# A change to a kernel

A Trainium2 kernel in raw Bass. Each change is traced through the code before it is run; then its result is given, and at the end why.

## The inputs

From the reference program:

~~~python
D_MODEL = 1024
BATCH = 1
SEQ = 256
DEPTH = 2
N_A_LAYERS = DEPTH // 2
N_B_LAYERS = DEPTH - N_A_LAYERS
CHUNK = 128
A_EXPAND = 2
A_WIDTH = A_EXPAND * D_MODEL
A_GROUPS = 16
A_GROUP_DIM = A_WIDTH // A_GROUPS
HEAD_DIM = 64
N_Q_HEADS = D_MODEL // HEAD_DIM
N_KV_HEADS = max(1, N_Q_HEADS // 8)
Q_PER_KV = N_Q_HEADS // N_KV_HEADS
B_WIDTH = N_Q_HEADS * HEAD_DIM
KV_WIDTH = N_KV_HEADS * HEAD_DIM
WINDOW = 128
ROPE_THETA = 10000.0
EPS = 1e-5
DEPTH_2 = 1
N_HEADS_NA = 8
N_HEADS_DIL = 8
D_NA = N_HEADS_NA * HEAD_DIM
D_DIL = N_HEADS_DIL * HEAD_DIM
D_MIX = D_NA + D_DIL
GRID_W = 64
NA_ROWS_MAX = 8
NA_COLS = 16
DIL_CONFIGS = ((128, 1), (512, 4), (2048, 16))
Q_BLOCK = 128
PEER_HEADS = 8
PEER_NKEYS = 128
PEER_N = PEER_NKEYS * PEER_NKEYS
PEER_DKEY = 256
PEER_TOPK = 16
PEER_TOKEN_BLOCK = 128
EPS_2 = 1e-6
_drawn_inputs = setup_inputs
def setup_inputs(seed=0):
    out = dict(first_inputs(seed))
    for name, value in second_inputs(seed + 1).items():
        if name != "x":
            out[name + "_2"] = value
    return out
def setup_inputs(seed=0):
    import zlib
    import numpy as np
    out = dict(_drawn_inputs(seed))
    spreads = {}
    factors = {'a_norm_g': 2.884,
     'a_ln_g': 7.664,
     'a_ln_b': 7.675,
     'a_bs': 3.901,
     'kv_norm_g': 5.844,
     'b_kv': 2.689,
     'b_norm_g': 5.599,
     'b_bq': 6.683,
     'b_sinks': 2.951,
     'norm1_g_2': 3.843,
     'na_rpb_2': 2.723,
     'out_norm_na_g_2': 60.495,
     'out_norm_dil_g_2': 57.524,
     'final_g_2': 22.632,
     'norm2_g_2': 15.012}
    for name, (base, spread) in spreads.items():
        noise = np.random.default_rng([zlib.crc32(name.encode()), seed]).standard_normal(out[name].shape)
        drawn = base * np.exp(spread * noise) if base else spread * noise
        out[name] = __import__('jax').numpy.asarray(drawn.astype(out[name].dtype))
    for name, factor in factors.items():
        out[name] = (out[name] * factor).astype(out[name].dtype)
    return out
~~~

## The kernel

This version passes the check below. Parts that the changes do not touch are left out, as marked.

~~~python
from contextlib import ExitStack
import numpy as np
import concourse.bass as bass
from concourse import mybir
F32 = mybir.dt.float32
F32R = mybir.dt.float32r
U32 = mybir.dt.uint32
I32 = mybir.dt.int32
ALU = mybir.AluOpType
ACT = mybir.ActivationFunctionType
AX_X = mybir.AxisListType.X
P = 128
T = 256
NT = T // P
D = 1024
KC = D // P
# ... lines 17 to 26 left out
EPS_A = 1e-5
EPS_B = 1e-6
RING = 4
# ... lines 30 to 45 left out
assert C_WQ % RING == 2 and EARLY % RING == 0 and C_UV % RING == 2
V_AG, V_KG, V_BG, V_BQ, V_BK, V_N1, V_N2 = 0, 8, 16, 24, 32, 33, 41
V_ADAB, V_OG = 49, 49 + NMOD
V_FG = V_OG + 8
NVEC = V_FG + 8
# ... lines 51 to 55 left out
        self.eng, self.sem, self.n = eng, sem, 0
# ... lines 57 to 77 left out
def two_block_kernel(nc, stream, xT, vecs, cI, cB, rows, wsT, adaT, att_bias, skT, spill, out):
    with ExitStack() as ctx:
        def sb(name, shape, dt=F32):
            return ctx.enter_context(nc.sbuf_tensor(name, shape, dt))
        def sem(name):
            return ctx.enter_context(nc.semaphore(name))
        raw = sb("raw", [P, RING, CW])
        WH = sb("WH", [P, RING, CW], F32R)
        WL = sb("WL", [P, RING, CW], F32R)
        X1 = sb("X1", [P, 2, KC, T], F32R)
        X1H, X1L = X1[:, 0], X1[:, 1]
        idio = sb("idio", [P, 2 * P])
        ident, iota = idio[:, 0:P], idio[:, P:2 * P]
        ones = sb("ones", [P, P])
        vec = sb("vec", [P, NVEC])
# ... lines 93 to 106 left out
        def at(name, kib, shape, dt=F32):
            off = int(kib * 1024)
            assert off + int(np.prod(shape[1:])) * 4 <= T * NK * 4, name
            return nc.alloc_sbuf_tensor_at(name, shape, dt, offset=base + off)
        x = at("x", 0, [P, KC, T])
        uR = at("uR", 8, [P, 2, T])
        X2H = at("X2H", 8, [P, KC, T], F32R)
        X2L = at("X2L", 16, [P, KC, T], F32R)
        YH = at("YH", 24, [P, AG, T], F32R)
        YL = at("YL", 40, [P, AG, T], F32R)
# ... lines 117 to 124 stand in the diff
        bsb = at("bsb", 108, [P, AG, P])
        cBt = at("cBt", 116, [P, 9 * P])
        perm, cosT, sinT = cBt[:, 0:P], cBt[:, P:3 * P], cBt[:, 3 * P:5 * P]
        mask = cBt[:, 5 * P:9 * P]
        R = at("R", 120.5, [P, 2, T])
        nm = at("nm", 122.5, [P, T])
        nt = at("nt", 123.5, [P, T])
# ... lines 132 to 177 left out
        rtok = small[:, 112:116]
# ... lines 179 to 182 left out
        mv = small[:, 152:156]
        rstd, st0, st1 = small[:, 156:158], small[:, 158:160], small[:, 160:162]
        st2, fsum = small[:, 162:163], small[:, 164:166]
        ps = ctx.enter_context(nc.psum_tensor("ps", [P, 8, 512], F32))
        gate_l, i1_l, i2_l = ps[:, 2, 0:T], ps[:, 2, T:2 * T], ps[:, 3, 0:T]
        v_second = ps[:, 4, 0:T].rearrange("p (r k) -> p r k", k=TOPK)
        i_second = ps[:, 4, T:2 * T].rearrange("p (r k) -> p r k", k=TOPK)
        place_key = ps[:, 5, 0:T].rearrange("p (r k) -> p r k", k=TOPK)
        first_u = ps[:, 6, 0:T].bitcast(U32).rearrange("p (r k) -> p r k", k=TOPK)
# ... lines 192 to 198 stand in the diff
        dve_link, act_link = sem("dve_link"), sem("act_link")
        sum_ready, psn_ready, m_ready, root_ready, r_ready = (
            sem("sum_ready"), sem("psn_ready"), sem("m_ready"), sem("root_ready"), sem("r_ready"))
        rt_ready, rtok_ready, add_ready = sem("rt_ready"), sem("rtok_ready"), sem("add_ready")
        ones_ready, cb_ready = sem("ones_ready"), sem("cb_ready")
        sq_ready, sacc_done, x_ready, xr_ready = sem("sq_ready"), sem("sacc_done"), sem("x_ready"), sem("xr_ready")
        xg_ready, xh_ready, xl_ready = sem("xg_ready"), sem("xh_ready"), sem("xl_ready")
        yf_ready, yh_ready, yl_ready = sem("yf_ready"), sem("yh_ready"), sem("yl_ready")
        v_out, st_done = sem("v_out"), sem("st_done")
        ln_m, ln_root, xhat_ready = sem("ln_m"), sem("ln_root"), sem("xhat_ready")
# ... lines 209 to 238 left out
        def _(sp):
            def load(c, g=None, group=None, j=0):
                if g is not None or c >= RING:
                    sp.wait_ge(l_done, up(c - RING + 1, g, RING))
                slot = c % RING
                if g is None:
                    sp.dma_start(raw[:, slot, :], stream[c]).then_inc(raw_in[slot], 16)
                else:
                    sp.dma_start(raw[:, slot:slot + 1, :], group[j][:, bass.ds(g, 1), :]).then_inc(raw_in[slot], 16)
            def groups(c, n):
                return stream[c:c + RING * n].rearrange("(g j) p n -> j p g n", j=RING)
# ... lines 250 to 258 stand in the diff
            load(3)
            sp.dma_start(ada[:, 0, :], adaT[0]).then_inc(ada_in[0], 16)
            later = ([(ws[:, :, :], wsT, a_in)], [(lng[:, :, :].rearrange("p g n -> p (g n)"), row(D, AW), a_in)],
                     [(lnb[:, :, :].rearrange("p g n -> p (g n)"), row(D + AW, AW), a_in)],
                     [(bsb[:, :, :].rearrange("p g n -> p (g n)"), row(D + 2 * AW, AW), a_in)],
                     [(cBt[:, :], cB, b_in), (bvb[:, :], row(D + 3 * AW, P), b_in),
                      (sinkb[:, :, :].rearrange("p m k -> p (m k)"), row(D + 3 * AW + P, 32), b_in)])
            for k, loads in enumerate(later):
                for j in range(RING):
                    load(RING * (k + 1) + j)
                    if j == 1:
                        for dst, src, done in loads:
                            sp.dma_start(dst, src).then_inc(done, 16)
            first = len(later) + 1
            rounds = NCHUNK // RING
            cs = groups(RING * first, rounds - first)
            with sp.Fori(0, rounds - first) as g:
                for j in range(RING):
                    load(RING * first + j, g, cs, j)
            for c in range(RING * rounds, NCHUNK):
                load(c)
            for t in range(NT):
                sp.wait_ge(out_ready, t + 1)
                sp.dma_start(out[t * P:(t + 1) * P, :], yo[:, t, :]).then_inc(out_done, 16)
            sp.wait_ge(out_done, 16 * NT)
# ... lines 284 to 290 left out
        def of_four(row, e, half):
            return row[:, 8 * e + 4 * half:8 * e + 4 * half + 4].unsqueeze(2).broadcast_to([P, 4, NK])
# ... lines 293 to 298 left out
        def _(act):
# ... lines 300 to 310 left out
            def hi(c, g=None):
                slot = c % RING
                act.wait_ge(raw_in[slot], up((c // RING + 1) * 16, g, 16))
                if g is not None or c >= RING:
                    act.wait_ge(chunk_done, up(c - RING + 1, g, RING))
                act.activation(WH[:, slot, :], raw[:, slot, :], ACT.Copy).then_inc(h_done, 1)
            def root(k):
# ... lines 318 to 343 stand in the diff
                    load_ada(q + 1, g)
# ... lines 345 to 350 stand in the diff
            act.wait_ge(ln_m, 1)
            act.activation(st1, st0, ACT.Sqrt).then_inc(ln_root, 1)
            act.activation(small[:, 166:167], vec[:, 0:1], ACT.Silu).then_inc(act_link, 1)
            def y_high(n, g=None):
                act.wait_ge(yf_ready, up(n + 1, g, 2))
                act.activation(tiles(YH, n, g, 2), tmp[4 + n % 2][:, :].unsqueeze(1), ACT.Copy).then_inc(yh_ready, 1)
            def ug_step(n, g=None):
                hi(C_UG + 3 + 2 * n, g)
                hi(C_UG + 4 + 2 * n, g)
# ... lines 360 to 372 left out
            def sq_gained(n, g=None):
                act.wait_ge(x_ready, up(8 + n + 1, g, 4))
                act.wait_ge(sacc_done, up(8 + 2 * n - 1, g, 8))
                act.activation(tmp[4][:, :].unsqueeze(1), tiles(x, n, g, 4), ACT.Square).then_inc(sq_ready, 1)
                act.wait_ge(sacc_done, up(8 + 2 * n, g, 8))
                act.activation(tmp[3][:, :].unsqueeze(1), tiles(x, n, g, 4), ACT.Square,
                               scale=column(vec[:, V_FG:V_FG + 8], n, g, 4)).then_inc(sq_ready, 1)
            def sq_tile(k, src, ready, value, n, g, per):
# ... lines 381 to 383 left out
                act.activation(tmp[4][:, :].unsqueeze(1), tiles(src, n, g, per), ACT.Square).then_inc(sq_ready, 1)
            def aout_after(n, g=None):
                for i, XH in enumerate((X1H, X2H)):
                    act.wait_ge(xg_ready, up(2 * n + i + 1, g, 4))
                    act.activation(tiles(XH, n, g, 2), tmp[2 * i + n % 2][:, :].unsqueeze(1),
                                   ACT.Copy).then_inc(xh_ready, 1)
                sq_tile(n, x, x_ready, n + 1, n, g, 2)
            def aout_step(n, g=None):
                hi(C_AOUT + 3 + 2 * n, g)
                load_ada(25 + n, g)
                hi(C_AOUT + 4 + 2 * n, g)
# ... lines 395 to 402 left out
            hi(C_KV + 3)
            root(1)
            hi(C_KV + 4)
# ... lines 406 to 417 left out
            def pt_out(p, g):
# ... lines 419 to 421 left out
                for h in range(2):
                    act.activation(pT[:, h, :, :].rearrange("p k t -> p (k t)"), ps[:, 6 + h, :],
                                   ACT.Copy).then_inc(pt_ready, 1)
            def swa_step(m, g=None):
                if m < 8:
                    hi(C_QG + 3 + 2 * m, g)
                    hi(C_QG + 4 + 2 * m, g)
                if g is not None or m >= 3:
                    act.wait_ge(yf_ready, up(AG + m - 2, g, 2))
                    act.activation(tiles(YH, m - 3, g, 2), tmp[4 + (m + 1) % 2][:, :].unsqueeze(1),
                                   ACT.Copy).then_inc(yh_ready, 1)
# ... lines 433 to 451 left out
            def bout_step(n, g=None):
                hi(C_BOUT + 3 + n, g)
# ... lines 454 to 461 left out
            act.wait_ge(m_ready, 4)
            act.activation(nt[:, :], nm[:, :], ACT.Sqrt).then_inc(root_ready, 1)
            def x1_high(n0, shifts):
                for kc in range(KC):
                    act.wait_ge(xg_ready, n0 - KC + kc + 1)
                    act.activation(X1H[:, kc, :], F[:, kc, :], ACT.Identity,
                                   bias=shifts[:, kc:kc + 1]).then_inc(xh_ready, 1)
            x1_high(3 * KC, mod[:, 0:8])
            act.wait_ge(r_ready, 3)
# ... lines 471 to 474 left out
            act.dma_start(sk[:, :, :], skT).then_inc(sk_in, 16)
            def v2_step(q, g):
                hi(C_V2 + 2 * q + 3, g)
                act.wait_ge(chunk_done, up(C_V2 + 2 * q + 2, g, 4))
                for t in range(NT):
                    act.activation(tiles(vC[:, t, :].rearrange("p (q n) -> p q n", n=T), q, g, 2),
                                   ps[:, q % 2 * 2 + t:q % 2 * 2 + t + 1, 0:T], ACT.Copy).then_inc(v_out, 1)
                hi(C_V2 + 2 * q + 4, g)
# ... lines 483 to 485 left out
            def mix_step(m, g=None):
                if m < 8:
                    hi(C_QK + 2 * m + 3, g)
                    act.wait_ge(chunk_done, up(C_QK + 2 * m + 1, g, 4))
                    act.wait_ge(s_mm, up(8 + m - 1, g, 2))
                    act.activation(qs[:, m % 2, :], ps[:, m % 2, 0:T], ACT.Copy).then_inc(qt_ready, 1)
                    hi(C_QK + 2 * m + 4, g)
                if m == 8:
                    hi(C_COUT + 3)
# ... lines 495 to 498 left out
                if m == 8:
                    root(4)
# ... lines 501 to 507 left out
            def norm_high(k):
                for n in range(4 * k, 4 * k + 4):
                    act.wait_ge(yf_ready, AG + 8 + n + 1)
                    act.activation(YH[:, n, :], FY[:, n, :], ACT.Copy).then_inc(yh_ready, 1)
            norm_high(0)
            root(5)
# ... lines 514 to 516 left out
            def cout_step(n, g=None):
                if g is not None or n >= 1:
                    hi(C_COUT + 3 + n, g)
# ... lines 520 to 526 left out
            root(6)
# ... lines 528 to 531 left out
            for i in range(4):
                link(act.activation(xtok[:, i // 2, i % 2 * 512:i % 2 * 512 + 512], ps[:, 4 + i, :], ACT.Copy))
            act.dma_start(spill[:, 0:NT * D], xtok[:, :, :].rearrange("p t n -> p (t n)")).then_inc(spill_done, 16)
            act.wait_ge(tr_mm, 2)
            for i in range(2):
                link(act.activation(g2b[:, i * 512:i * 512 + 512], ps[:, 2 + i, :], ACT.Copy))
            act.dma_start(spill[:, NT * D:NT * D + D], g2b[:, :]).then_inc(spill_done, 16)
            def qt_out(n, g=None):
# ... lines 540 to 542 left out
                act.activation(qt[:, n % 2, :], ps[:, n % 2, 0:T], ACT.Copy).then_inc(qt_ready, 1)
            def sc_out(n, g=None):
# ... lines 545 to 547 left out
                act.activation(sc[:, n % 2, :, :].rearrange("p t n -> p (t n)"), ps[:, 2 + n % 2, 0:T],
                               ACT.Copy).then_inc(sc_ready, 1)
            def wq_step(n, g=None):
                hi(C_WQ + 3 + n, g)
# ... lines 552 to 559 left out
            def early_step(j, g=None):
                hi(C_U + 3 + j, g)
# ... lines 562 to 569 left out
            act.activation(tmp[2][:, :], i2_l, ACT.Copy).then_inc(lt_ready, 1)
            act.wait_ge(spill_done, 32)
            def hot_second(e):
                o = O2b[:, e % 2, :, :].rearrange("p k n -> p (k n)")
                act.wait_ge(dist_ready, e + 1)
                act.activation(o, o, ACT.Square).then_inc(dist2_ready, 1)
                act.wait_ge(dist2_ready, e + 1)
                act.activation(o, o, ACT.Relu, bias=ones[:, 0:1], scale=-1.0).then_inc(hot2_ready[1], 1)
            def gates_out(e):
                act.wait_ge(gate_mm, 2 * e + 2)
                src = ps[:, gate_bank(e):gate_bank(e) + 2, :].rearrange("p b (t n) -> p (b t) n", t=4)
                act.activation(A[:, in_place(e):NK, 8 * e:8 * e + 8].rearrange("p j t -> p t j"),
                               src[:, :, in_place(e):NK], ACT.Copy).then_inc(gate_out, 1)
# ... lines 583 to 590 left out
            for e in range(ROUNDS):
                hi(C_U + TOP + 3 + e)
# ... lines 593 to 598 left out
            def early_down(j, g=None):
                if g is not None or j >= 2:
                    act.wait_ge(chunk_done, up(C_V1 + j - 1, g, 4))
                act.activation(wvH[:, j % 2:j % 2 + 1, :], tiles(A, j, g, 4), ACT.Copy).then_inc(wh_ready, 1)
                hi(C_V1 + 3 + j, g)
            fours(act, EARLY, early_down)
            def gelu(i, g=None):
# ... lines 606 to 608 left out
                act.activation(tmp[i % 2][:, :], ps[:, i % 2, T:2 * T], ACT.Copy).then_inc(half_ready, 1)
                act.wait_ge(pre_ready, up(i + 1, g, 2))
                act.activation(tmp[i % 2][:, :], tmp[i % 2][:, :], ACT.Gelu).then_inc(gelu_ready, 1)
            def w_high(i, g=None):
                act.wait_ge(w_ready, up(i + 1, g, 2))
                act.wait_ge(chunk_done, up(C_UV + 2 * i - 1, g, 4))
                act.activation(wvH[:, i % 2, :], tmp[2 + i % 2][:, :], ACT.Copy).then_inc(wh_ready, 1)
            hi(C_UV + 3)
            gelu(0)
            w_high(0)
            hi(C_UV + 4)
            hi(C_UV + 5)
            def column_step(i, g=None):
                gelu(i, g)
                w_high(i, g)
                hi(C_UV + 4 + 2 * i, g)
                hi(C_UV + 5 + 2 * i, g)
# ... lines 626 to 639 left out
            act.activation(small[:, 167:168], vec[:, 0:1], ACT.Sqrt, scale=0.0).then_inc(act_link, 1)
            for t in range(NT):
                act.wait_ge(fy_ready, t + 1)
                act.activation(sqf[:, t, :], yo[:, t, :], ACT.Square, accum_out=fsum[:, t:t + 1]).then_inc(fsum_ready, 1)
                act.wait_ge(ln_m, t + 2)
                act.activation(st1[:, t:t + 1], st0[:, t:t + 1], ACT.Sqrt).then_inc(ln_root, 1)
        @block.vector
        def _(dve):
            link = Chain(dve, dve_link)
            def lo(c, g=None):
                slot = c % RING
                dve.wait_ge(h_done, up(c + 1, g, RING))
                if g is not None or c >= RING:
                    dve.wait_ge(chunk_done, up(c - RING + 1, g, RING))
                dve.tensor_tensor(WL[:, slot, :], raw[:, slot, :], WH[:, slot, :].bitcast(F32),
                                  ALU.subtract).then_inc(l_done, 1)
            def ada_tile(n, g=None):
# ... lines 657 to 659 left out
                dve.tensor_tensor_reduce(ada[:, n % 2, :], ada[:, n % 2, :], cb[:, :], 1.0, 0.0,
                                         ALU.mult, ALU.add, st2).then_inc(ada_sum, 1)
                dve.wait_ge(ada_sum, up(n + 1, g, 2))
                dve.tensor_copy(column(modT, n, g, 2), st2).then_inc(ada_used, 1)
            def newton(y, m, t, last):
                link(dve.tensor_tensor(t, y, y, ALU.mult))
                link(dve.tensor_tensor(t, t, m, ALU.mult))
                link(dve.tensor_scalar(t, t, -0.5, 1.5, ALU.mult, ALU.add))
                dve.tensor_tensor(y, y, t, ALU.mult).then_inc(last, 1)
            def rms(k, width, eps, sums):
                dve.wait_ge(psn_ready, k + 1)
                dve.tensor_scalar(nm[:, :], sums, 1.0 / width, eps, ALU.mult, ALU.add).then_inc(m_ready, 1)
                dve.wait_ge(root_ready, k + 1)
                link(dve.reciprocal(R[:, k % 2, :], nt[:, :]))
                newton(R[:, k % 2, :], nm[:, :], nt[:, :], r_ready)
                dve.wait_ge(r_ready, k + 1)
            def rms_tokens(k):
                dve.wait_ge(rt_ready, k + 1)
                dve.tensor_copy(rtok[:, 2 * k:2 * k + 2],
# ... lines 679 to 700 stand in the diff
                    dve.bn_stats(tiles(vst[:, t, :, :], q, g, 2),
# ... lines 702 to 714 stand in the diff
            dve.wait_ge(ln_r, 1)
            for t in range(NT):
                dve.tensor_scalar(V[:, t, :], V[:, t, :], mv[:, 2 * t:2 * t + 1], rstd[:, t:t + 1],
                                  ALU.subtract, ALU.mult).then_inc(xhat_ready, 1)
            def y_low(n, count, src, g, per):
                dve.wait_ge(yh_ready, up(count + 1, g, per))
                dve.tensor_tensor(tiles(YL, n, g, per), src, tiles(YH, n, g, per).bitcast(F32),
                                  ALU.subtract).then_inc(yl_ready, 1)
            def sv_bias(n, g=None):
                dve.wait_ge(sv_mm, up(n + 1, g, 2))
                dve.tensor_tensor(tmp[2 + n % 2][:, :].rearrange("p (c t) -> p c t", c=NT),
                                  ps[:, 4 + n % 2, 0:T].rearrange("p (c t) -> p c t", c=NT),
                                  tiles(bsb, n, g, 2).broadcast_to([P, NT, P]), ALU.add).then_inc(svb_ready, 1)
            def ug_step(n, g=None):
                lo(C_UG + 3 + 2 * n, g)
# ... lines 730 to 732 left out
                dve.tensor_tensor(uR[:, n % 2, :], ps[:, n % 2, 0:T], R[:, 0, :], ALU.mult).then_inc(ur_ready, 1)
                lo(C_UG + 4 + 2 * n, g)
                dve.wait_ge(chunk_done, up(C_UG + 2 + 2 * n, g, 4))
                dve.tensor_tensor(tmp[n % 2][:, :], ps[:, 2 + n % 2, 0:T], R[:, 0, :], ALU.mult).then_inc(gr_ready, 1)
# ... lines 737 to 754 left out
            def aout_low(n, g=None):
                for i, (XH, XL) in enumerate(((X1H, X1L), (X2H, X2L))):
                    x_low(XL, XH, n, KC + 2 * n + i, tmp[2 * i + n % 2][:, :].unsqueeze(1), g, 2, 4)
            def aout_step(n, g=None):
                lo(C_AOUT + 3 + 2 * n, g)
                lo(C_AOUT + 4 + 2 * n, g)
                dve.wait_ge(chunk_done, up(C_AOUT + 2 + 2 * n, g, 4))
                dve.tensor_tensor(tiles(x, n, g, 2), tiles(x, n, g, 2), ps[:, n % 2:n % 2 + 1, 0:T],
                                  ALU.add).then_inc(x_ready, 1)
                ada_tile(24 + n, g)
                dve.wait_ge(x_ready, up(n + 1, g, 2))
                for i, gain in enumerate((V_KG, V_BG)):
                    dve.tensor_scalar(tmp[2 * i + n % 2][:, :].unsqueeze(1), tiles(x, n, g, 2),
                                      column(vec[:, gain:gain + 8], n, g, 2), None, ALU.mult).then_inc(xg_ready, 1)
# ... lines 769 to 777 left out
            link(dve.tensor_tensor(mod[:, 0:32], modT[:, 0:32], vec[:, V_ADAB:V_ADAB + 32], ALU.add))
            link(dve.tensor_scalar(s1, mod[:, 8:16], 1.0, None, ALU.add))
            link(dve.tensor_tensor(s1, s1, vec[:, V_N1:V_N1 + 8], ALU.mult))
            link(dve.scalar_tensor_tensor(out=s1, in0=s1, scalar=float(D) ** 0.5, in1=vec[:, V_FG:V_FG + 8],
                                          op0=ALU.mult, op1=ALU.mult))
            lo(C_KV + 3)
            rms(1, D, EPS_A, ps[:, 7, 0:T])
            def rope_in(i, bank, bcol, g=None):
                dve.tensor_tensor(tmp[0][:, :], ps[:, bank, 0:T], R[:, 1, :], ALU.mult).then_inc(t_ready, 1)
# ... lines 787 to 789 left out
                dve.tensor_scalar(qb[:, i % 2, :], tmp[0][:, :], bcol, None, ALU.add).then_inc(qb_ready, 1)
# ... lines 791 to 795 left out
            dve.wait_ge(b_in, 48)
            dve.wait_ge(chunk_done, C_KV + 1)
            rope_in(0, 6, vec[:, V_BK:V_BK + 1])
            lo(C_KV + 4)
            rope_out(0, 6)
            rms_tokens(1)
            dve.wait_ge(rtok_ready, 2)
            dve.wait_ge(chunk_done, C_KV + 2)
            for t in range(NT):
                dve.scalar_tensor_tensor(out=vB[:, t, :], in0=ps[:, 5, t * P:(t + 1) * P],
                                         scalar=rtok[:, 2 + t:3 + t], in1=bvb[:, :],
                                         op0=ALU.mult, op1=ALU.add).then_inc(v_ready, 1)
            def soft_in(p, g, sinks):
# ... lines 809 to 818 left out
                ins = dve.scalar_tensor_tensor(out=s[:, :, :].rearrange("p (h t) k -> p h (t k)", h=2),
                                               in0=ps[:, 4:6, :], scalar=HD ** -0.5, in1=b,
                                               op0=ALU.mult, op1=ALU.add)
# ... lines 822 to 831 left out
                if sinks:
                    dve.tensor_tensor(dsk.unsqueeze(1), negm.unsqueeze(1), sink, ALU.add).then_inc(dsk_ready, 1)
            def soft_sum(p, g, sinks):
                par = p % 2
                dve.wait_ge(p_ready, up(4 * p + 4, g, 8))
                if sinks:
                    dve.wait_ge(es_ready, up(p + 1, g, 2))
                    dve.tensor_tensor(small_den[:, par, :], small_den[:, par, :], small_es[:, par, :],
                                      ALU.add).then_inc(den_ready, 1)
# ... lines 841 to 851 left out
            def swa_step(m, g=None):
                later = g is not None or m >= 3
                y = tmp[4 + (m + 1) % 2][:, :].unsqueeze(1)
                if m < 8:
                    lo(C_QG + 3 + 2 * m, g)
# ... lines 857 to 861 left out
                if m < 8:
                    dve.wait_ge(chunk_done, up(C_QG + 1 + 2 * m, g, 4))
                    rope_in(m + 1, m % 2, column(vec[:, V_BQ:V_BQ + 8], m, g, 2), g)
                if 1 <= m <= 8:
# ... lines 866 to 868 left out
                    dve.scalar_tensor_tensor(out=tiles(sgate, m - 1, g, 2), in0=th[:, k:k + 1, :], scalar=1.0,
                                             in1=gr2[:, k:k + 1, :], op0=ALU.add, op1=ALU.mult).then_inc(th_ready, 1)
                if 2 <= m <= 9:
                    o_out(m - 2, g)
                if m < 8:
                    lo(C_QG + 4 + 2 * m, g)
                if later:
                    y_low(m - 3, AG + m - 3, y, g, 2)
                if m < 8:
                    dve.wait_ge(chunk_done, up(C_QG + 2 + 2 * m, g, 4))
                    dve.scalar_tensor_tensor(out=gr2[:, m % 2, :], in0=ps[:, 2 + m % 2, 0:T], scalar=0.5,
                                             in1=R[:, 1, :], op0=ALU.mult, op1=ALU.mult).then_inc(gr_ready, 1)
# ... lines 881 to 894 left out
            def bout_step(n, g):
                lo(C_BOUT + 3 + n, g)
                dve.wait_ge(chunk_done, up(C_BOUT + n + 1, g, 4))
                dve.tensor_tensor(tiles(x, n, g, 4), tiles(x, n, g, 4), ps[:, n % 2:n % 2 + 1, 0:T],
                                  ALU.add).then_inc(x_ready, 1)
# ... lines 900 to 903 left out
            dve.tensor_scalar(first_mean, ps[:, 7, 0:T], 1.0 / D, EPS_A, ALU.mult, ALU.add).then_inc(m_ready, 1)
            dve.wait_ge(m_ready, 3)
            dve.scalar_tensor_tensor(out=nm[:, :], in0=first_mean, scalar=EPS_B * D, in1=ps[:, 7, T:2 * T],
                                     op0=ALU.mult, op1=ALU.add).then_inc(m_ready, 1)
            dve.wait_ge(root_ready, 3)
            link(dve.reciprocal(R[:, 0, :], nt[:, :]))
            newton(R[:, 0, :], nm[:, :], nt[:, :], r_ready)
            dve.wait_ge(r_ready, 3)
            def modulated(k, gains, shifts, r):
                def low(kc):
                    dve.wait_ge(xh_ready, (3 + k) * KC + kc + 1)
                    dve.scalar_tensor_tensor(out=X1L[:, kc, :], in0=F[:, kc, :], scalar=shifts[:, kc:kc + 1],
                                             in1=X1H[:, kc, :].bitcast(F32), op0=ALU.add,
# ... lines 917 to 923 left out
            modulated(0, s1, mod[:, 0:8], R[:, 0, :])
            def v2_step(q, g):
                lo(C_V2 + 2 * q + 3, g)
                lo(C_V2 + 2 * q + 4, g)
# ... lines 928 to 930 left out
            def normed(n):
                dve.scalar_tensor_tensor(out=FY[:, n, :], in0=oT[:, n, :], scalar=vec[:, V_OG + n:V_OG + n + 1],
                                         in1=R[:, n // 4, :], op0=ALU.mult, op1=ALU.mult).then_inc(yf_ready, 1)
            def normed_low(n):
                y_low(n, AG + 8 + n, FY[:, n:n + 1, :], None, 1)
            def mix_step(m, g=None):
                if m < 8:
                    lo(C_QK + 2 * m + 3, g)
                if m == 8:
                    lo(C_COUT + 3)
# ... lines 941 to 945 left out
                if m == 9:
                    dve.wait_ge(root_ready, 5)
                    link(dve.reciprocal(R[:, 0, :], nt[:, :]))
                    newton(R[:, 0, :], nm[:, :], nt[:, :], r_ready)
                    dve.wait_ge(r_ready, 5)
# ... lines 951 to 954 left out
                if m == 8:
                    dve.wait_ge(psn_ready, 5)
                    dve.tensor_scalar(nm[:, :], ps[:, 0, T:2 * T], 2.0 / D, EPS_B, ALU.mult, ALU.add).then_inc(m_ready, 1)
                if m == 9:
                    normed(1)
                if m < 8:
                    lo(C_QK + 2 * m + 4, g)
# ... lines 962 to 969 left out
                if g is None and m == 0:
                    dve.wait_ge(root_ready, 4)
                    link(dve.reciprocal(R[:, 1, :], nt[:, :]))
                    newton(R[:, 1, :], first_mean, nt[:, :], r_ready)
# ... lines 974 to 979 left out
            rms(5, D // 2, EPS_B, ps[:, 7, 0:T])
# ... lines 981 to 987 left out
            link(dve.tensor_tensor(mod[:, 32:48], modT[:, 32:48], vec[:, V_ADAB + 32:V_ADAB + 48], ALU.add))
            link(dve.tensor_scalar(s2, mod[:, 32:40], 1.0, None, ALU.add))
            link(dve.tensor_tensor(s2, s2, vec[:, V_N2:V_N2 + 8], ALU.mult))
            def cout_step(n, g=None):
                if g is not None or n >= 1:
                    lo(C_COUT + 3 + n, g)
                dve.wait_ge(chunk_done, up(C_COUT + n + 1, g, 4))
                dve.scalar_tensor_tensor(out=tiles(x, n, g, 4), in0=ps[:, n:n + 1, 0:T],
                                         scalar=column(mod[:, 16:24], n, g, 4), in1=tiles(x, n, g, 4),
                                         op0=ALU.mult, op1=ALU.add).then_inc(x_ready, 1)
# ... lines 998 to 1000 left out
            dve.tensor_tensor(diags[:, :, :], ident.unsqueeze(1).broadcast_to([P, KC, P]),
# ... lines 1002 to 1005 left out
            rms(6, D, EPS_B, ps[:, 7, 0:T])
            modulated(1, s2, mod[:, 24:32], R[:, 0, :])
            def top16(rows, firsts, bests, places, taken):
                a = [link.mark(dve.max(b[:, 0:8], row)) for row, b in zip(rows, bests)]
                for row, b, place, first in zip(rows, bests, places, a):
                    link.after(first)
                    link.mark(dve.max_index(place[:, 0:8], b[:, 0:8], row))
                c = [taken.mark(dve.match_replace(rest, b[:, 0:8], row, NEG)) for row, rest, b in zip(rows, firsts, bests)]
# ... lines 1014 to 1033 left out
            for a, b, n, at0 in steps_:
# ... lines 1035 to 1041 left out
                link.mark(dve.tensor_tensor(cand[:, :, at0:at0 + w], va, vb, ALU.add))
                link.mark(dve.scalar_tensor_tensor(out=cid[:, :, at0:at0 + w], in0=ia, scalar=float(NK), in1=ib,
                                                   op0=ALU.mult, op1=ALU.add))
# ... lines 1045 to 1054 left out
            link(dve.scalar_tensor_tensor(out=cid[:, :, :], in0=iota[:, 0:NCAND].unsqueeze(1).broadcast_to([P, R16, NCAND]),
                                          scalar=float(NK * NK), in1=cid[:, :, :], op0=ALU.mult, op1=ALU.add))
# ... lines 1057 to 1064 left out
            link(dve.tensor_reduce(zsum[:, :], best[:, :, :], AX_X, ALU.add))
# ... lines 1066 to 1106 left out
            def early_down(j, g=None):
# ... lines 1108 to 1112 left out
                lo(C_V1 + 3 + j, g)
            fours(dve, EARLY, early_down)
            def up_sum(i, g=None):
                dve.wait_ge(half_ready, up(i + 1, g, 2))
                dve.tensor_tensor(tmp[i % 2][:, :], ps[:, i % 2, 0:T], tmp[i % 2][:, :],
                                  ALU.add).then_inc(pre_ready, 1)
# ... lines 1119 to 1130 left out
            lo(C_UV + 3)
            gated(0)
            w_low(0)
            lo(C_UV + 4)
            lo(C_UV + 5)
            def column_step(i, g=None):
                gated(i, g)
                w_low(i, g)
                lo(C_UV + 4 + 2 * i, g)
                lo(C_UV + 5 + 2 * i, g)
# ... lines 1141 to 1150 left out
            def last_sum(t):
# ... lines 1152 to 1155 left out
                dve.tensor_tensor(yo[:, t, :], yo[:, t, :], xt2[:, t, :], ALU.add).then_inc(fy_ready, 1)
            def last_mean(t):
                dve.wait_ge(fsum_ready, t + 1)
                dve.tensor_scalar(st0[:, t:t + 1], fsum[:, t:t + 1], 1.0 / D, EPS_B, ALU.mult, ALU.add).then_inc(ln_m, 1)
            def last_norm(t):
# ... lines 1161 to 1163 left out
                newton(y, st0[:, t:t + 1], st1[:, t:t + 1], ln_r)
# ... lines 1165 to 1174 left out
        def _(pool):
            pool.wait_ge(sq_ready, 1)
            pool.tensor_tensor(xg0[:, 0:4, :], sq0[:, 0:4, :], sq0[:, 4:8, :], ALU.add).then_inc(add_ready, 1)
            pool.wait_ge(add_ready, 1)
            pool.tensor_tensor(xg0[:, 4:6, :], xg0[:, 0:2, :], xg0[:, 2:4, :], ALU.add).then_inc(add_ready, 1)
            pool.wait_ge(add_ready, 2)
            pool.tensor_tensor(tmp[5][:, :], xg0[:, 4, :], xg0[:, 5, :], ALU.add).then_inc(sum_ready, 1)
            pool.wait_ge(a_in, 64)
# ... lines 1183 to 1186 left out
            def v_affine(n, g=None):
# ... lines 1188 to 1196 left out
                pool.tensor_tensor(dst, dst, tiles(lnb, n, g, 2).broadcast_to([P, NT, P]), ALU.add)\
# ... lines 1198 to 1222 left out
            def add_square(k, acc, g=None):
                pool.wait_ge(sq_ready, up(k + 2, g, 1))
                if g is not None or k >= 1:
                    pool.wait_ge(sacc_done, up(k, g, 1))
                pool.tensor_tensor(acc, acc, tmp[4][:, :], ALU.add).then_inc(sacc_done, 1)
# ... lines 1228 to 1230 left out
            def rope(i, dst, waits, g=None):
# ... lines 1232 to 1238 left out
                pool.tensor_tensor(dst, t3[:, k, :], tmp[2 + k][:, :], ALU.add).then_inc(q_ready, 1)
# ... lines 1240 to 1251 left out
            with pool.Fori(0, KC) as g:
                for k, (acc, square) in enumerate(((tmp[5], tmp[4]), (tmp[2], tmp[3]))):
                    pool.wait_ge(sq_ready, up(8 + k + 2, g, 2))
                    pool.wait_ge(sacc_done, up(8 + k, g, 2))
                    pool.tensor_tensor(acc[:, :], acc[:, :], square[:, :], ALU.add).then_inc(sacc_done, 1)
            pool.wait_ge(psn_ready, 4)
            clear(tmp[5][:, :], 4)
            pool.wait_ge(r_ready, 4)
            for kc in range(KC):
                pool.tensor_tensor(x[:, kc, :], x[:, kc, :], R[:, 1, :], ALU.mult).then_inc(xr_ready, 1)
                pool.wait_ge(xr_ready, kc + 1)
                pool.tensor_scalar(x[:, kc, :], x[:, kc, :], vec[:, V_FG + kc:V_FG + kc + 1], None,
# ... lines 1264 to 1274 left out
            def pool_low(c, g=None):
                slot = c % RING
                pool.wait_ge(h_done, up(c + 1, g, RING))
# ... lines 1278 to 1283 left out
                    pool.wait_ge(gate_mm, 2 * e - 2)
                pool.tensor_tensor(O2b[:, e % 2, :, :], iota4, of_four(tmp[2], e, 1), ALU.subtract).then_inc(dist_ready, 1)
            distance(0)
            distance(1)
            for e in range(ROUNDS):
                pool_low(C_U + TOP + 3 + e)
                if e + 2 < ROUNDS:
# ... lines 1291 to 1298 stand in the diff
                    for i, (a, b) in enumerate(((sH, mH), (sH, mL), (sL, mH))):
                        mm = pe.matmul(out_ap, a(kc), b(kc), start=(first and kc == 0 and i == 0),
                                       stop=(last and kc == KC - 1 and i == 2))
                return mm
            def weight(W, slot, n=1):
                if n == 1:
                    return lambda kc: W[:, slot, kc * P:(kc + 1) * P]
# ... lines 1306 to 1308 left out
            def feature_tile(c, g, bank, XH, XL, k0=0, first=True, last=True):
                pe.wait_ge(l_done, up(c + 1, g, RING))
                mm = product(ps[:, bank, 0:T], (weight(WH, c % RING), weight(WL, c % RING)),
                             (acts(XH, k0), acts(XL, k0)), first=first, last=last)
                mm.then_inc(chunk_done, 1)
            def token_tiles(c, g, bank, XH, XL, n):
                pe.wait_ge(l_done, up(c + n, g, RING))
                for t in range(NT):
                    def x_tile(X):
                        return lambda kc: X[:, kc, t * P:(t + 1) * P]
                    o = ps[:, bank + t, 0:n * P] if n > 1 else ps[:, bank, t * P:(t + 1) * P]
                    if n > 1:
                        o = o.rearrange("p (a n) -> p a n", a=n)
                    mm = product(o, (x_tile(XH), x_tile(XL)),
                                 (weight(WH, c % RING, n), weight(WL, c % RING, n)))
                mm.then_inc(chunk_done, n)
# ... lines 1325 to 1334 stand in the diff
            for kc in range(KC):
                pe.wait_ge(xl_ready, kc + 1)
                for t in range(NT):
                    o = ps[:, t, 0:2 * P].rearrange("p (a n) -> p a n", a=2)
                    xh, xl = X1H[:, kc, t * P:(t + 1) * P], X1L[:, kc, t * P:(t + 1) * P]
# ... lines 1340 to 1352 stand in the diff
                if later:
                    pe.wait_ge(ur_ready, up(n - 1, g, 2))
                feature_tile(C_UG + 2 * n, g, n % 2, X1H, X1L)
                if later:
                    pe.wait_ge(gr_ready, up(n - 1, g, 2))
                feature_tile(C_UG + 1 + 2 * n, g, 2 + n % 2, X1H, X1L)
            def sv_step(n, g=None):
# ... lines 1360 to 1391 left out
            feature_tile(C_KV, None, 6, X1H, X1L)
            spread(1, sacc_done, KC, tmp[5][:, :])
            token_tiles(C_KV + 1, None, 5, X1H, X1L, 1)
            pe.wait_ge(b_in, 48)
# ... lines 1396 to 1405 left out
            def turn_probs(p, g):
# ... lines 1407 to 1409 left out
                for h in range(2):
                    for kt in range(NT):
                        for t in range(NT):
                            k = kt * NT + t
                            mm = pe.transpose(ps[:, 6 + h, k * P:(k + 1) * P],
                                              pr[:, 2 * h + t, kt * P:(kt + 1) * P], ident)
# ... lines 1416 to 1422 left out
                                           pT[:, h, kt * NT + t, :], v_of(kt, h),
                                           start=(kt == 0), stop=(kt == NT - 1))
                mm.then_inc(o_mm, 1)
            def turn_out(p, g):
                pe.wait_ge(on_ready, up(p + 1, g, 2))
                for t in range(NT):
# ... lines 1429 to 1435 stand in the diff
                    if g is not None or m >= 2:
                        pe.wait_ge(rope_s, up(m, g, 2))
                    feature_tile(C_QG + 2 * m, g, m % 2, X2H, X2L)
                if 1 <= m <= 8:
                    pe.wait_ge(q_ready, up(m + 1, g, 2))
                    if g is not None or m >= 2:
# ... lines 1442 to 1476 left out
            wh, wl = weight(WH, C_V2 % RING, 2), weight(WL, C_V2 % RING, 2)
            for kc in range(KC):
                pe.wait_ge(xl_ready, 3 * KC + kc + 1)
                for t in range(NT):
                    o = ps[:, t, 0:2 * P].rearrange("p (a n) -> p a n", a=2)
                    xh, xl = X1H[:, kc, t * P:(t + 1) * P], X1L[:, kc, t * P:(t + 1) * P]
# ... lines 1483 to 1485 left out
            token_tiles(C_V2 + 2, None, 2, X1H, X1L, 2)
            with pe.Fori(1, 2) as g:
                for q in range(2):
                    pe.wait_ge(v_out, up(16 + 2 * q - 2, g, 4))
                    token_tiles(C_V2 + 2 * q, g, 2 * q, X1H, X1L, 2)
            vCv = vC[:, :, :].rearrange("p t (m n) -> p t m n", n=P)
            def mix_step(m, g=None):
                if m < 8:
                    pe.wait_ge(v_out, 24) if g is None and m < 2 else pe.wait_ge(qt_ready, up(m - 1, g, 2))
                    feature_tile(C_QK + 2 * m, g, m % 2, X1H, X1L)
# ... lines 1496 to 1512 left out
                if m < 8:
                    if g is not None or m >= 3:
                        pe.wait_ge(ot_done, up(m - 2, g, 2))
                    feature_tile(C_QK + 2 * m + 1, g, 2 + m % 2, X1H, X1L)
# ... lines 1517 to 1522 left out
            def cout_half(n, k0):
                pe.wait_ge(l_done, C_COUT + n + 1)
                wh, wl = weight(WH, (C_COUT + n) % RING), weight(WL, (C_COUT + n) % RING)
# ... lines 1526 to 1532 left out
            pe.wait_ge(m_ready, 5)
# ... lines 1534 to 1544 left out
            pe.wait_ge(m_ready, 7)
            for t in range(NT):
                for kc in range(KC):
                    mm = pe.transpose(ps[:, 4 + 2 * t + kc // 4, kc % 4 * P:(kc % 4 + 1) * P],
                                      x[:, kc, t * P:(t + 1) * P], ident)
# ... lines 1550 to 1555 left out
            pe.wait_ge(sk_in, 16)
# ... lines 1557 to 1564 left out
            def wq_step(n, g=None):
                pe.wait_ge(qt_ready, up(8 + n - 1, g, 4))
                feature_tile(C_WQ + n, g, n % 2, X1H, X1L)
# ... lines 1568 to 1570 left out
            for kc in range(KC):
                pe.wait_ge(xl_ready, 4 * KC + kc + 1)
                for n in range(2):
                    wh, wl = weight(WH, (C_WQ + n) % RING), weight(WL, (C_WQ + n) % RING)
                    xh, xl = X1H[:, kc, :], X1L[:, kc, :]
# ... lines 1576 to 1587 left out
            def early_up(j, g=None):
# ... lines 1589 to 1592 left out
                feature_tile(C_U + j, g, j % 2, X1H, X1L)
# ... lines 1594 to 1597 left out
            for row, src in ((gate_l, best), (i1_l, i1), (i2_l, i2)):
                for t in range(NT):
                    mm = pe.transpose(row[:, t * P:(t + 1) * P],
                                      src[:, t * PH:(t + 1) * PH, :].rearrange("p h k -> p (h k)"), ident)
            mm.then_inc(lt_mm, 1)
            for e in range(ROUNDS):
# ... lines 1604 to 1618 left out
                feature_tile(C_U + TOP + e, None, (TOP + e) % 2, X1H, X1L)
            def down(j, c, g=None, per=2, first=False, last=False):
                pe.wait_ge(l_done, up(c + 1, g, RING))
                pe.wait_ge(wl_ready, up(j + 1, g, per))
                slot = c % RING
# ... lines 1624 to 1635 left out
            def up_tile(i, c, g=None):
                if g is not None or i >= 2:
                    pe.wait_ge(pre_ready, up(i - 1, g, 2))
                pe.wait_ge(l_done, up(c + 1, g, RING))
                wh, wl = weight(WH, c % RING), weight(WL, c % RING)
                for kc in range(KC):
                    pe.matmul(ps[:, i % 2, :].rearrange("p (x t) -> p x t", x=2), wh(kc), X1[:, :, kc, :],
                              start=(kc == 0), stop=False, skip_group_check=True)
                    mm = pe.matmul(ps[:, i % 2, 0:T], wl(kc), X1H[:, kc, :], start=False, stop=(kc == KC - 1),
# ... lines 1645 to 1658 left out
def _constants():
    ident = np.eye(P, dtype=np.float32)
# ... lines 1661 to 1682 left out
    return np.concatenate([ident, iota], 1), np.concatenate([perm, cosT, sinT, mask], 1), dil
# ... lines 1684 to 1693 left out
def kernel(**inputs):
# ... lines 1695 to 1719 left out
    vecs = np.concatenate([cols(x) for x in (
# ... lines 1721 to 1731 left out
    arrays = {
        "stream": stream,
        "xT": a["x"][0].T.reshape(KC, P, T).transpose(1, 0, 2),
        "vecs": vecs, "cI": cI, "cB": cB, "rows": rows,
# ... lines 1736 to 1748 left out
~~~

## The check

Each version is built for the chip and then run in the instruction-level simulator with its race detector on. The run must end, and the outputs must be finite and agree with the reference within bounds. A version can fail by a data race, a semaphore race, a deadlock, NaN or inf, wrong values, a read of memory that it has not written, or a refusal by the build. The simulator fills memory that was never written with NaN and refuses most reads of bytes that still belong to an earlier tile.

## Change 1, to the kernel above

~~~diff
--- before.py
+++ after.py
@@ -117,8 +117,8 @@
         ada = at("ada", 56, [P, 2, D])
         cb = at("cb", 64, [P, D])
         V = at("V", 68, [P, NT, AW])
-        sq0 = at("sq0", 68, [P, KC, T])
-        xg0 = at("xg0", 76, [P, KC, T])
+        sq0 = at("sq0", 24, [P, KC, T])
+        xg0 = at("xg0", 32, [P, KC, T])
         lng = at("lng", 84, [P, AG, P])
         lnb = at("lnb", 92, [P, AG, P])
         ws = at("ws", 100, [P, AG, P])
@@ -192,7 +192,8 @@
         second_u = ps[:, 6, T:2 * T].bitcast(U32).rearrange("p (r k) -> p r k", k=TOPK)
         raw_in = [sem(f"raw_in{i}") for i in range(RING)]
         h_done, l_done, chunk_done = sem("h_done"), sem("l_done"), sem("chunk_done")
-        x_in, c_in, a_in, b_in, sk_in = sem("x_in"), sem("c_in"), sem("a_in"), sem("b_in"), sem("sk_in")
+        vec_in, c_in, a_in, b_in, sk_in = sem("vec_in"), sem("c_in"), sem("a_in"), sem("b_in"), sem("sk_in")
+        x_in = [sem(f"x_in{i}") for i in range(2)]
         ada_in = [sem(f"ada_in{i}") for i in range(2)]
         bias_in = [sem(f"bias_in{i}") for i in range(2)]
         ada_used = sem("ada_used")
@@ -250,9 +251,10 @@
             def row(lo, n):
                 return rows[lo:lo + n].partition_broadcast(P)
             load(0)
-            sp.dma_start(vec[:, :], vecs).then_inc(x_in, 16)
-            sp.dma_start(x[:, :, :], xT).then_inc(x_in, 16)
             load(1)
+            sp.dma_start(vec[:, :], vecs).then_inc(vec_in, 16)
+            for h in range(2):
+                sp.dma_start(x[:, 4 * h:4 * h + 4, :], xT[:, 4 * h:4 * h + 4, :]).then_inc(x_in[h], 16)
             sp.dma_start(idio[:, :], cI).then_inc(c_in, 16)
             sp.dma_start(cb[:, :], row(0, D)).then_inc(c_in, 16)
             load(2)
@@ -318,26 +320,24 @@
                 act.wait_ge(m_ready, k + 1)
                 act.activation(nt[:, :], nm[:, :], ACT.Sqrt).then_inc(root_ready, 1)
             hi(0)
-            act.wait_ge(x_in, 32)
+            hi(1)
+            act.wait_ge(vec_in, 16)
             for kc in range(KC):
+                act.wait_ge(x_in[kc // 4], 16)
                 act.activation(X1H[:, kc, :], x[:, kc, :], ACT.Copy,
                                scale=vec[:, V_AG + kc:V_AG + kc + 1]).then_inc(xh_ready, 1)
-            hi(1)
-            act.activation(sq0[:, :, :], x[:, :, :], ACT.Square).then_inc(sq_ready, 1)
             hi(2)
             hi(3)
-            root(0)
+            act.activation(sq0[:, :, :], x[:, :, :], ACT.Square).then_inc(sq_ready, 1)
             act.wait_ge(c_in, 32)
             act.activation(cb[:, :], cb[:, :], ACT.Silu).then_inc(cb_ready, 1)
             def v_step(q, g=None):
                 if g is not None or q >= 1:
                     hi(2 * q + 3, g)
                 act.wait_ge(chunk_done, up(2 * q + 2, g, 4))
-                act.wait_ge(rtok_ready, 1)
                 for t in range(NT):
                     act.activation(tiles(V[:, t, :].rearrange("p (q n) -> p q n", n=T), q, g, 2),
-                                   ps[:, q % 2 * 2 + t:q % 2 * 2 + t + 1, 0:T], ACT.Copy,
-                                   scale=rtok[:, t:t + 1]).then_inc(v_out, 1)
+                                   ps[:, q % 2 * 2 + t:q % 2 * 2 + t + 1, 0:T], ACT.Copy).then_inc(v_out, 1)
                 if g is None and q == 0:
                     act.dma_start(ada[:, 1, :], adaT[1]).then_inc(ada_in[1], 16)
                 else:
@@ -345,6 +345,7 @@
                 hi(2 * q + 4, g)
             for q in range(2):
                 v_step(q)
+            root(0)
             with act.Fori(1, 4) as g:
                 for q in range(2):
                     v_step(q, g)
@@ -679,22 +680,21 @@
                                 ps[:, 7, T:2 * T].rearrange("p (t c) -> p t c", c=P)[:, :, 0]).then_inc(rtok_ready, 1)
             dve.memset(ones[:, :], 1.0).then_inc(ones_ready, 1)
             lo(0)
-            dve.wait_ge(x_in, 32)
+            lo(1)
+            dve.wait_ge(vec_in, 16)
             for kc in range(KC):
+                dve.wait_ge(x_in[kc // 4], 16)
                 dve.wait_ge(xh_ready, kc + 1)
                 dve.scalar_tensor_tensor(out=X1L[:, kc, :], in0=x[:, kc, :], scalar=vec[:, V_AG + kc:V_AG + kc + 1],
                                          in1=X1H[:, kc, :].bitcast(F32), op0=ALU.mult,
                                          op1=ALU.subtract).then_inc(xl_ready, 1)
-            for c in range(1, RING):
-                lo(c)
-            rms(0, D, EPS_A, ps[:, 7, 0:T])
+            lo(2)
+            lo(3)
             dve.wait_ge(cb_ready, 1)
             def v_step(q, g=None):
                 if g is not None or q >= 1:
                     lo(2 * q + 3, g)
                 ada_tile(q, g)
-                if g is None and q == 0:
-                    rms_tokens(0)
                 lo(2 * q + 4, g)
                 for t in range(NT):
                     dve.wait_ge(v_out, up(2 * q + t + 1, g, 4))
@@ -702,13 +702,17 @@
                                  tiles(V[:, t, :].rearrange("p (q n) -> p q n", n=T), q, g, 2)).then_inc(st_done, 1)
             for q in range(2):
                 v_step(q)
+            rms(0, D, EPS_A, ps[:, 7, 0:T])
             with dve.Fori(1, 4) as g:
                 for q in range(2):
                     v_step(q, g)
+            rms_tokens(0)
+            dve.wait_ge(rtok_ready, 1)
             dve.wait_ge(st_done, 16)
             for t in range(NT):
                 link(dve.bn_aggr(mv[:, 2 * t:2 * t + 2], vst[:, t, :, :]))
-            dve.tensor_scalar(st0, mv[:, 1:4:2], 1.0, EPS_A, ALU.mult, ALU.add).then_inc(ln_m, 1)
+            dve.scalar_tensor_tensor(out=st0, in0=rtok[:, 0:2], scalar=EPS_A, in1=mv[:, 1:4:2],
+                                     op0=ALU.mult, op1=ALU.add).then_inc(ln_m, 1)
             dve.wait_ge(ln_root, 1)
             link(dve.reciprocal(rstd, st1))
             newton(rstd, st0, st1, ln_r)
@@ -1291,8 +1295,6 @@
                     distance(e + 2)
         @block.tensor
         def _(pe):
-            pe.wait_ge(ones_ready, 1)
-            pe.wait_ge(c_in, 32)
             def product(out_ap, stat, mov, k0=0, first=True, last=True):
                 sH, sL, mH, mL = (*stat, *mov)
                 for kc in range(KC):
@@ -1325,10 +1327,9 @@
             def spread(k, ready, count, acc, bank=7, at0=0):
                 pe.wait_ge(ready, count)
                 pe.matmul(ps[:, bank, at0:at0 + T], ones[:, :], acc, start=True, stop=True).then_inc(psn_ready, 1)
-            def turn_rms(k):
-                pe.wait_ge(r_ready, k + 1)
+            def turn_row(row):
                 for t in range(NT):
-                    mm = pe.transpose(ps[:, 7, T + t * P:T + (t + 1) * P], R[:, k % 2, t * P:(t + 1) * P], ident)
+                    mm = pe.transpose(ps[:, 7, T + t * P:T + (t + 1) * P], row[:, t * P:(t + 1) * P], ident)
                 mm.then_inc(rt_ready, 1)
             pe.wait_ge(l_done, 2)
             wh, wl = weight(WH, 0, 2), weight(WL, 0, 2)
@@ -1340,13 +1341,16 @@
                     for i, (a, b) in enumerate(((xh, wh), (xh, wl), (xl, wh))):
                         mm = pe.matmul(o, a, b(kc), start=(kc == 0 and i == 0), stop=(kc == KC - 1 and i == 2))
             mm.then_inc(chunk_done, 2)
+            token_tiles(2, None, 2, X1H, X1L, 2)
+            pe.wait_ge(ones_ready, 1)
             spread(0, sum_ready, 1, tmp[5][:, :])
-            token_tiles(2, None, 2, X1H, X1L, 2)
-            turn_rms(0)
             with pe.Fori(1, 4) as g:
                 for q in range(2):
                     pe.wait_ge(v_out, up(2 * q - 2, g, 4))
                     token_tiles(2 * q, g, 2 * q, X1H, X1L, 2)
+            pe.wait_ge(c_in, 32)
+            pe.wait_ge(m_ready, 1)
+            turn_row(nm)
             pe.wait_ge(v_out, 16)
             def ug_step(n, g=None):
                 later = g is not None or n >= 2
@@ -1429,7 +1433,8 @@
                     mm = pe.transpose(ps[:, 2 + (p + 1) % 2, T + t * P:T + (t + 1) * P], on[:, t, :], ident)
                 mm.then_inc(ot_mm, 1)
             rope_turn(0, 6)
-            turn_rms(1)
+            pe.wait_ge(r_ready, 2)
+            turn_row(R[:, 1, :])
             pe.wait_ge(v_ready, 2)
             def swa_step(m, g=None):
                 if m < 8:
~~~

### Trace

1. The hunks, in order.
- sq0 moves from 68 to 24 KiB and xg0 from 76 to 32.
- x_in becomes two semaphores and vec_in is new.
- SP issues load(1) earlier and loads x in two halves.
- ACT does hi(1) before the X1H copies and the square after hi(3). root(0) moves behind v_step(1), and the V copies lose both the rtok scale and its wait.
- DVE does lo(1) before the X1L loop. rms(0) moves behind v_step(1) and rms_tokens(0) behind the loop. st0 takes rtok[:, 0:2].
- PE drops its opening waits, puts spread(0) after token_tiles(2), and transposes nm into bank 7 after the loop.
- turn_row replaces turn_rms, with an explicit r_ready 2 wait before the second use.

2. Bytes of sq0 and xg0. Each is 8 * 256 * 4 = 8 KiB, so they cover 24-32 and 32-40, exactly YH (16 * 1 KiB). V covers 68-84. Could V have stayed over the scratch? No: V is now copied without any wait on the norm, so the move is needed. Who next writes 24-40? The printed writer is `y_high`, after yf_ready. That follows the gated products, which need R[:, 0, :] from rms(0). rms(0) waits psn_ready 1, the spread waits sum_ready 1, and Pool posts that after its last xg0 read. Each link is a semaphore on the producing instruction, so the reuse is ordered. Other tiles in the left-out lines cannot be placed.

3. Input loads. `vec` has vec_in 16 and each half of x has its own semaphore at 16. ACT waits vec_in, then x_in[0] for kc 0..3 and x_in[1] for kc 4..7; DVE does the same. The two DMAs do not share a count, so the partial-completion hazard the Trainium skill gives in "DMA: Bandwidth & Descriptors" does not arise. The whole-x square comes after ACT has met both halves. Pool reads sq0 only after sq_ready 1. All printed uses of the old x_in name are replaced.

4. The first chunks. ACT: hi(0), hi(1), eight X1H, hi(2), hi(3). DVE: lo(0), lo(1), eight X1L, lo(2), lo(3). PE waits `l_done, 2`, then xl_ready 1..8, and posts chunk_done 2. lo(1) needs h_done 2, which ACT gives before X1H, so nothing waits backwards. token_tiles(2) needs l_done 4 and gives chunk_done 4, without sum_ready.

5. Does the late root(0) close a cycle?
- ACT v_step(0) waits chunk_done 2, copies banks 0 and 1, then hi(4) needs chunk_done 1 and raw_in[0] 32; SP's load(4) needs l_done 1.
- v_step(1) has hi(5) with chunk_done 2, then chunk_done 4, banks 2 and 3, and hi(6) with chunk_done 3.
- load_ada's own wait is unseen. If it asks that ada slot 0 be used, ada_tile(0) on DVE comes earlier, before lo(4), and needs only cb_ready and its ada data.
- DVE v_step(1) gets v_out 3 and 4 and h_done 7 from ACT before root(0). Then rms(0) needs psn_ready 1: PE reaches that after chunk_done 4, with the sum coming from Pool after ACT's square. DVE posts m_ready 1, ACT's root(0) answers root_ready 1, and DVE finishes R.
No arrow returns.

6. The loop, first trip g=1, q=0: PE waits v_out 2 and l_done 6, which lo(5) gave before rms(0). ACT hi(7) needs chunk_done 4, then waits 6. q=1: v_out 4 and l_done 8; lo(7) and lo(8) are in DVE's loop. Middle trip, g=2, q=1, is chunks 10 and 11: PE waits v_out 8 and l_done 12. Last trip, g=3, q=1: PE waits v_out 12 and l_done 16, while DVE's lo(17) and lo(18) ask for chunk_done 14 and 15. PE gives 14 and then 16 without them. DVE then waits in rms_tokens(0) for rt_ready 1, and PE gets there from c_in 32 and m_ready 1, both long met.

7. Bank 7. The spread writes columns 0:T and DVE reads them for nm; m_ready 1 is attached to that read. PE writes T:2T only after `pe.wait_ge(m_ready, 1)`, so the PSUM page's bank collision cannot occur between this pair. A transpose has no accumulation to spoil here. DVE then reads T:2T after rt_ready 1. The next printed write of bank 7, spread(1), needs sacc_done KC, built from x_ready updates that DVE makes after the rtok copy. The loop itself uses banks 0..3, each pair guarded by v_out.

8. Is nm intact when PE reads it late? newton writes y and t, here R[:, 0, :] and nt, and only reads nm as m. rms(1) rewrites nm after psn_ready 2, which PE posts behind the transposes; the TensorE page says its matmuls complete in program order. ident is waited for through c_in 32 and ones through ones_ready before the spread. The old r_ready 1 wait left PE, but PE no longer reads R there, and R[:, 1, :] gets its own r_ready 2.

9. The arithmetic. Let u be the unscaled value, m = mean square plus EPS_A, and r = m^-1/2. The old result is (u - mean) r / sqrt(var r^2 + EPS_A) = (u - mean) / sqrt(var + EPS_A m). The new st0 is `rtok * EPS_A + mv[:, 1:4:2]`, and rtok now holds m, not r. Does any other reader still want r in rtok[:, 0:2]? The printed ACT reader was removed; the KV bias uses rtok[:, 2 + t], filled from R[:, 1, :]. The shapes are [P, 2] on all three operands, SBUF fp32, with immediate EPS_A: legal on VectorE. The u-g path still multiplies by R[:, 0, :].

10. Same-engine reads. rtok is waited for through rtok_ready 1. mv comes through link, the same chain as before the change; its body is left out, but the old st0 relied on the identical call. DVE newton(R) ends with r_ready and a wait. bn_stats reads V after v_out, and bn_aggr follows st_done 16. DVE overwrites V with xhat after ln_r, behind those statistics; ACT's sixteen V writes were all awaited.

11. tmp[5] stays live for the later spread. PE reads it before psn_ready 1, and the u-g consumers that reuse tmp sit behind rms(0) or xhat_ready, both later. Pool's lines 1183 to 1186 are left out, so nothing is claimed for them.

12. Weighing. No printed line yields a cycle, an unordered access or a wrong factor. The riskiest new access is the late read of nm into bank 7, closed by `pe.wait_ge(m_ready, 1)`. The reuse of 24-40 KiB is closed by sum_ready and psn_ready. Remaining risk lies in left-out placements. The forecast is that the version passes.

Verdict before the run: it passes the check (chance of passing: 88 in 100).

### Result

The version passed the check. It also gave the right result on a Trainium2 chip.

## Why change 1 passed

A near version failed with a data race:

~~~text
RaceCondition: Single-core race (core 0)
WRITE(V_60) without proper synchronization with prior op READ(sq0_61) which is Pool instruction #6, but this WRITE is only synchronized with Pool instructions through #4.
Prior Instruction I-5049 :  PL TensorTensor wait:S[sq_ready]>=1 out=[dt.float32@xg0_62_set:[[2048, 128], [1, 1024]]] in=[dt.float32@sq0_61_set:[[2048, 128], [1, 1024]], dt.float32@sq0_61_set+1024:[[2048, 128], [1, 1024]]] op=AluOpType.add  update:S[add_ready]++1
Current Instruction I-257 : ACT Activation wait:S[chunk_done]>=2 out=[dt.float32@V_60_set:[[4096, 128], [1, 256]]] in=[dt.float32@ps_set:[[4096, 128], [1, 256]], 0, 1, 0] func=ActivationFunctionType.Copy  update:S[v_out]++1
~~~

From that version to this one:

~~~diff
--- before.py
+++ after.py
@@ -118,6 +118,6 @@
         cb = at("cb", 64, [P, D])
         V = at("V", 68, [P, NT, AW])
-        sq0 = at("sq0", 68, [P, KC, T])
-        xg0 = at("xg0", 76, [P, KC, T])
+        sq0 = at("sq0", 24, [P, KC, T])
+        xg0 = at("xg0", 32, [P, KC, T])
         lng = at("lng", 84, [P, AG, P])
         lnb = at("lnb", 92, [P, AG, P])
~~~

The easiest place to break was the storage of `sq0` and `xg0`. At 68 and 76 KiB they lie under `V = at("V", 68, ...)`, which covers 68 to 84. In the kernel before the change, two waits on ACT protected that overlap: the m_ready wait of `root(0)`, which stood before the V copies, and `act.wait_ge(rtok_ready, 1)`. Each put ACT's V copies behind the row norm, and so behind Pool's sums, through sum_ready and psn_ready. Change 1 moves `root(0)` behind `v_step(1)` and drops the rtok_ready wait, so the first V copies are held only by chunk_done. PE posts chunk_done 2 without sum_ready, as it did before, and now chunk_done 4 as well.

The near version keeps the old offsets. Its message names this pair: I-257, ACT writing V with only `wait:S[chunk_done]>=2`, against I-5049, Pool reading sq0, with the write synchronized only through Pool instruction #4 while the read is #6.

The lines `sq0 = at("sq0", 24, ...)` and `xg0 = at("xg0", 32, ...)` remove the overlap. They cover 24 to 40 KiB, the bytes of YH. The first printed YH writer, `y_high`, waits yf_ready; the printed products of the same steps need R from `rms(0)`, while the lines that post yf_ready there are left out. That call waits psn_ready 1, which follows sum_ready and Pool's last read of `xg0`.

The deciding rule, from the code and the message: bytes shared by two names need a semaphore path from the last read on one engine to the next write on another.

The trace in hindsight. The forecast was right. Step 2 decided it: it asked whether V could stay over the scratch, answered that "the move is needed", and traced YH's reuse through yf_ready, psn_ready and sum_ready. The near version's race confirms the first half. The recount of step 6 agrees: l_done 6, 8, 12 and 16, v_out 2, 4, 8 and 12, and chunk_done 14 and 15 for lo(17) and lo(18). Parts of steps 2, 5, 10 and 11 rest on left-out lines: other tiles at 24 to 40 KiB, the first posts of yf_ready, load_ada's wait, the body of `link`, and the later users of tmp[5]. The pass settles these for the simulator; the right result on the chip is a separate run.

To carry over. When a change removes a wait from a writer, or moves one behind it, list every buffer that shares its bytes and check that each earlier reader still reaches the writer through a semaphore. Where scratch is moved instead, make the same check against the next writer of its new bytes.
